# A change to a kernel

A Trainium2 kernel in raw Bass. Each change is traced through the code before it is run; then its result is given, and at the end why.

## The inputs

From the reference program:

~~~python
D_MODEL = 1024
BATCH = 1
SEQ = 512
DEPTH = 1
GRID_W = 64
CTX_LEN = 256
N_MOD = 6
DIFF_HEADS = 4
DIFF_DH = 64
DIFF_VD = 2 * DIFF_DH
ATTN_WIDTH = DIFF_HEADS * DIFF_VD
HY_WIDTH = D_MODEL - ATTN_WIDTH
HY_ORDER = 2
HY_DIRS = 2
HY_EMB_DIM = 33
HY_BANDS = (HY_EMB_DIM - 1) // 2
HY_FILTER_ORDER = 64
HY_DECAY_TARGET = 1e-2
HY_FAST_DECAY_PCT = 0.3
HY_SLOW_DECAY_PCT = 1.5
Q_COLS = DIFF_HEADS * 2 * DIFF_DH
K_COLS = Q_COLS
V_COLS = ATTN_WIDTH
HY_COLS = (HY_ORDER + 1) * HY_WIDTH
IN_COLS = Q_COLS + K_COLS + V_COLS + HY_COLS
MIX_WIDTH = ATTN_WIDTH + HY_WIDTH
D_FF = 2816
SHORT_CONV = 3
ROPE_BASE = 10000.0
QBLOCK = 128
EPS = 1e-6
F32 = jnp.float32
MEM_LEN = 256
MIX_WIDTH_2 = D_MODEL
HGRN_WIDTH = MIX_WIDTH_2 // 2
MLSTM_WIDTH = MIX_WIDTH_2 - HGRN_WIDTH
HGRN_HEADS = 4
HGRN_HEAD_DIM = HGRN_WIDTH // HGRN_HEADS
MLSTM_HEADS = 4
MLSTM_HEAD_DIM = MLSTM_WIDTH // MLSTM_HEADS
CONV_WIDTH = 5
XATTN_HEADS = 4
XATTN_HEAD_DIM = D_MODEL // XATTN_HEADS
CHUNK = 64
def setup_inputs(seed=0):
    out = dict(first_inputs(seed))
    for name, value in second_inputs(seed + 1).items():
        if name != "x":
            out[name + "_2"] = value
    return out
def setup_inputs(seed=0):
    import zlib
    import numpy as np
    out = dict(_drawn_inputs(seed))
    spreads = {}
    factors = {'norm_mix': 8.0,
     'norm_ffn': 8.0,
     'lam_q1': 8.0,
     'lam_k1': 8.0,
     'lam_q2': 3.715,
     'lam_k2': 24.747,
     'subln': 8.0,
     'hy_conv_b': 8.0,
     'hy_freq': 8.0,
     'hy_norm': 8.0,
     'ffn_conv_b': 8.0,
     'norm_xattn_2': 8.0,
     'norm_mem_2': 7.825,
     'hgrn_norm_2': 2.779,
     'mlstm_conv_b_2': 8.0,
     'mlstm_norm_2': 3.15,
     'norm_mlp_2': 6.518}
    for name, (base, spread) in spreads.items():
        noise = np.random.default_rng([zlib.crc32(name.encode()), seed]).standard_normal(out[name].shape)
        drawn = base * np.exp(spread * noise) if base else spread * noise
        out[name] = __import__('jax').numpy.asarray(drawn.astype(out[name].dtype))
    for name, factor in factors.items():
        out[name] = (out[name] * factor).astype(out[name].dtype)
    return out
~~~

## The kernel

This version passes the check below. Parts that the changes do not touch are left out, as marked.

~~~python
import math
from contextlib import ExitStack
import concourse.bass as bass
from concourse import mybir
import numpy as np
F32 = mybir.dt.float32
I32 = mybir.dt.int32
ALU = mybir.AluOpType
ACT = mybir.ActivationFunctionType
AX = mybir.AxisListType.X
P = 128
D = 1024
L = 512
CTX = 256
MEM = 256
KD = D // P
NT = L // P
# ... lines 18 to 32 left out
XH = 4
XD = D // XH
# ... lines 35 to 61 left out
XQ_STEPS = [4, 6, 9, 10]
# ... lines 63 to 69 left out
PROJECTIONS = ["hi", "mv", "mq", "hg", "mk", "mo"]
COLUMNS = {"hi": 3, "hg": 4, "mq": 5, "mk": 6, "mv": 7, "mo": 8}
# ... lines 72 to 257 left out
def two_blocks(nc, io, out_dram):
    tables = {n: nc.inline_tensor(v, name="table_" + n).ap() for n, v in transform_tables().items()}
    jobs = job_plan()
# ... lines 261 to 267 left out
    with ExitStack() as ctx:
        def sb(name, shape, dt=F32):
            return ctx.enter_context(nc.sbuf_tensor(name, shape, dt))
        sems = {}
        def sem(name):
            if name not in sems:
                sems[name] = ctx.enter_context(nc.semaphore(name))
            return sems[name]
# ... lines 276 to 303 left out
        PS = [ctx.enter_context(nc.psum_tensor(f"bank{b}", [P, 512], F32)) for b in range(8)]
        def word_of(a):
            return 512 * a + (GAP if a >= GAP_AT else 0)
        def tiles(a, n):
            return arena[:, word_of(a):word_of(a) + 512 * n].rearrange("p (a b) -> p a b", b=512)
        def parts(name, a, n):
            return nc.alloc_sbuf_tensor_at(name, [P, n, 512], R32, offset=arena_at + 4 * word_of(a))[:]
        def tile(a):
            return arena[:, word_of(a):word_of(a) + 512]
        def words(a, n):
            return arena[:, word_of(a):word_of(a) + n]
# ... lines 315 to 321 left out
        Kdft = tiles(62, 4)
        Bdft = words(56, 8 * 256).rearrange("p (f t) -> p f t", f=8)
        folded = words(12, 4 * 512).rearrange("p (c d t) -> p c d t", c=HC, d=2)
        ctxT = words(66, KD * CTX).rearrange("p (k t) -> p k t", k=KD)
        Kre = [tiles(16 + 9 * o, 4) for o in range(2)]
        Kim = [tiles(20 + 9 * o, 4) for o in range(2)]
        u = tiles(34, 12)
        Psum_f = [tiles(34, 4), tiles(42, 4)]
        Diff_f = [tiles(38, 4), tiles(52, 4)]
        raw = tiles(34, 4)
# ... lines 332 to 334 left out
        w4 = words(46, 2048)
        kall = words(46, HEADS * KEYS).rearrange("p (m t) -> p m t", m=HEADS)
        qT = tiles(52, 4)
        hc = words(52, KD * CTX).rearrange("p (k t) -> p k t", k=KD)
        delta = words(56, 2048)
        vall = tiles(56, 6)
        kc_rows = tiles(60, 2)
        posT, w123 = tile(60), tile(61)
        xin = tiles(0, 8)
        x_sq = tiles(16, 8)
        x_parts = tile(16)
        Zdft, Zdft_lo = (parts(f"dft_z_{n}", a, 4).rearrange("p a c -> p (a c)").rearrange("p (t f) -> p t f", t=2)
                         for n, a in (("hi", 4), ("lo", 8)))
        zt_hi = parts("zt_hi", 0, 4)
        zt_lo = [parts(f"zt_lo_{d}", a, 2) for d, a in enumerate((54, 60))]
        mix = tiles(62, 8)
        hx1 = tiles(70, 8)
        Y = tiles(70, 8)
# ... lines 353 to 359 left out
        wT = [tiles(66, 3), tiles(80, 3)]
        abuf = [words(8 + 3 * i, 2 * KEYS).rearrange("p (m t) -> p m t", m=2) for i in range(2)]
        obuf = tile(83)
        lam_in = words(80, 4 * DH).rearrange("p (a d) -> p a d", a=4)
        lam_prod = words(81, 2 * DH).rearrange("p (a d) -> p a d", a=2)
        x = tiles(70, 8)
        xb = tiles(62, 8)
        W_hi = parts("weights_hi", 0, 16).rearrange("p (s a) c -> p s (a c)", s=2)
        W_hi_in = {kind: parts("weights_hi_" + kind, a, 8).rearrange("p a c -> p (a c)")
                   for kind, a in (("k", 8), ("q", 62), ("v", 8), ("hy", 62))}
        hx1_lo, hx1_hi = parts("hx1_lo", 70, 8), parts("hx1_hi", 0, 8)
        hc_lo, hc_hi = (parts(n, a, 4).rearrange("p a c -> p (a c)").rearrange("p (k t) -> p k t", k=KD)
                        for n, a in (("hc_lo", 52), ("hc_hi", 78)))
        mix_lo, mix_hi = parts("mix_lo", 62, 8), parts("mix_hi", 46, 8)
        xn, xn_lo, xn_hi = tiles(48, 8), parts("xn_lo", 48, 8), parts("xn_hi", 58, 8)
        xq_in, xq_lo, xq_hi = tiles(70, 8), parts("xq_lo", 70, 8), parts("xq_hi", 48, 8)
        mlp_hi = parts("mlp_hi", 70, 8)
        ff_lo, ff_hi = parts("ff_lo", 16, FFH[0]), parts("ff_hi", 32, FFH[0])
        ffa = [tile(28 + n) for n in range(4)]
        hx = tiles(0, 8)
        hx_hi, hx_lo = parts("hx_hi", 62, 8), parts("hx2_lo", 0, 8)
        W_hi_in2 = [parts(f"weights_hi_in2_{a}", a, 8).rearrange("p a c -> p (a c)") for a in (46, 54)]
        q2, kf, kb, Fc, Gc = (words(a, 2048) for a in (8, 12, 16, 20, 24))
        lff, lfb = words(28, 2048), words(32, 2048)
        AB = [(words(28 + 4 * i, 1024), words(30 + 4 * i, 1024)) for i in range(2)]
        S = [words(36 + 5 * i, 2560) for i in range(2)]
        masks_f = words(40, len(LEVELS) * P).rearrange("p (n t) -> p n t", t=P)
        zbuf, ebuf = [tile(36), tile(37)], [tile(38), tile(39)]
        Vh = tiles(46, 4)
        mix2 = tiles(50, 8)
        mq, mk = tiles(58, 4), tiles(70, 4)
        VW = P + 1
        Vm = words(74, NT * HEADS * VW).rearrange("p (j h c) -> p j h c", j=NT, h=HEADS)
        mk_raw = tiles(54, 4)
        wgate = words(44, 1024).rearrange("p (k c) -> p k c", k=KD)
        wgate_hi, wgate_lo = (parts("wgate_" + n, a, 2).rearrange("p a c -> p (a c)").rearrange("p (k c) -> p k c", k=KD)
                              for n, a in (("hi", 82), ("lo", 44)))
        xg_hi = parts("xg_hi", 54, 8)
        xg_lo = [parts("xg_lo_26", 26, 6)[:, k, :] for k in range(6)] + [parts("xg_lo_14", 14, 2)[:, k, :] for k in range(2)]
# ... lines 399 to 407 left out
        m_t, m_h = tile(29), [tile(28), tile(30)]
        m_diag = [tile(18), tile(19)]
        br_rows = [[tile(8 + 2 * h + d) for d in range(2)] for h in range(HEADS - 1)]
        limits = words(22, NT * 64).rearrange("p (t r) -> p t r", r=64)
        TILE_PAIRS = (((0, 1), (2, 3)), ((3, 2), (1, 0)))
        S2_f, S2_b = tiles(32, 4), [tiles(66, 4), tiles(36, 4)]
        def S2(h, d):
            return S2_b[h % 2] if d else S2_f
# ... lines 416 to 428 stand in the diff
        relu = [tile(a) for a in range(58, 62)]
        rsq = [tile(80), tile(81)]
        psum_full = sem("psum_full")
        psum_free = [sem(f"psum_free{b}") for b in range(8)]
        w_landed = [sem("w_landed0"), sem("w_landed1")]
        sq_ready, sq_used, sq_added = sem("sq_ready"), sem("sq_used"), sem("sq_added")
        rstd_ready, normed = sem("rstd_ready"), sem("normed")
        def full(eng, name):
            eng.wait_ge(psum_full, jobs[name] + 1)
            return PS[jobs[name] % 8]
        def done(eng, name):
            eng.wait_ge(psum_full, jobs[name] + 1)
        def free(ins, name):
            ins.then_inc(psum_free[jobs[name] % 8], 1)
# ... lines 443 to 456 left out
        high_parts = {n: [parts(f"weights_hi_in2_{n}_{a}", a, 4) for a in homes] for n, homes in HIGH_HOMES.items()}
# ... lines 458 to 467 left out
        low_parts = {key: parts(f"weights_lo_{key[0]}_{key[1]}", a, 8).rearrange("p a c -> p (a c)") for key, a in LOW_TILES.items()}
# ... lines 469 to 494 left out
        def near_count(hp, lev):
            return len(LEVELS) * hp + LEVELS.index(lev) + 1
# ... lines 497 to 501 left out
        def rows(w, c0, n):
            return w[:, c0:c0 + n].rearrange("(k p) c -> p k c", p=P)
        @block.sync
        def _(sp):
# ... lines 506 to 526 left out
            def slab(kind, n, w, c0):
# ... lines 528 to 534 left out
                put(s, k8(s), rows(w, c0, 512))
# ... lines 536 to 545 left out
            load(tiles(82, 2), io["rope"].rearrange("(a p) t -> p a t", p=P), "rope")
# ... lines 547 to 598 left out
            for n in range(RING + 1, 9):
                c0 = 512 * COLUMNS[PROJECTIONS[n - 3]]
                for m in range(HC):
                    done(sp, f"{PROJECTIONS[n - 4]}_{m}")
                    sp.dma_start(ring_columns("in2", n, m)[0], rows(io["w_in_2"], c0 + P * m, P)).then_inc(sem(f"ld_columns{m}"), 16)
# ... lines 604 to 640 left out
        def _(pe):
# ... lines 642 to 692 left out
            def mm3(ps, lh, ll, rh, rl, start, stop):
                mm(ps, lh, rh, start=start, stop=False)
                mm(ps, lh, rl, start=False, stop=False)
                return mm(ps, ll, rh, start=False, stop=stop)
# ... lines 697 to 974 left out
            def up_jobs(half, u_, i, first=False):
# ... lines 976 to 979 left out
                if u_ == 0:
# ... lines 981 to 984 left out
                    together([PS[n % 8] for n in js], hi, lo, (xn_hi, xn_lo), lambda k: pe.wait_ge(x_hi, operand_no["ffn", k] + 1),
# ... lines 986 to 1221 left out
            for m in range(4):
                split_product(f"out2_{4 + m}", w, m, "mix2", (mix2_hi, mix2_lo))
                if m == 0:
                    norm_sum("norm_mem", MEM)
# ... lines 1226 to 1231 left out
            for n in range(2):
                w = split_slab("xv", n)
                for t in range(2):
                    token_product(f"xv_{n}_{t}", t, "mem", hm_hi, hm_lo, w)
                if n == 0:
                    for g in range(4):
                        ps = begin(f"xk_{g}")
# ... lines 1239 to 1246 left out
            for g in range(4):
                evicted(pe, f"xk_{g}")
            for n in range(2):
                for t in range(2):
                    evicted(pe, f"xv_{n}_{t}")
            def probs_T(h, t):
                pe.wait_ge(sem("p_ready"), NT * h + t + 1)
                ps = begin(f"xt_{h}_{t}")
# ... lines 1255 to 1264 left out
                    for m, ps in enumerate(out3_banks):
                        for part in w:
                            mm(ps[:], part[:, k, P * m:P * m + P], ao_hi[:, k, :], start=k == KD // 2 and part is w[0], stop=False)
            for n in range(XH * NT + 2):
                if n < XH * NT:
                    h, t = divmod(n, NT)
                    if t == 0:
                        for k in range(2):
# ... lines 1273 to 1279 stand in the diff
                    probs_T(h, t)
                for m, k0, k1 in XQ_PARTS.get(n, ()):
                    ps = begin(f"xq_{4 + m}") if k1 == KD else open_bank(f"xq_{4 + m}")
                    c = slice(P * m, P * m + P)
                    for k in range(k0, k1):
                        operand("xa", k)
                        ins = mm3(ps[:], w_xq[0][:, k, c], w_xq[1][:, k, c], xq_hi[:, k, :], xq_lo[:, k, :], k == 0, k == KD - 1)
                    if k1 == KD:
                        end(ins)
                for m, k0, k1 in XO_PARTS.get(n, ()):
                    w = split_half("xo", 0)
                    ps = begin(f"out3a_{m}") if k1 == KD // 2 else open_bank(f"out3a_{m}")
                    c = slice(P * m, P * m + P)
                    for k in range(k0, k1):
                        operand("ao", k)
                        ins = mm3(ps[:], w[0][:, k, c], w[1][:, k, c], ao_hi[:, k, :], ao_lo[:, k, :], k == 0, k == KD // 2 - 1)
                    if k1 == KD // 2:
                        end(ins)
                if n >= XH * NT:
                    out3_high([KD // 2 + n - XH * NT])
                if n >= 2:
                    if t == NT - 1:
                        for t in range(NT):
                            evicted(pe, f"xt_{h}_{t}")
# ... lines 1304 to 1311 stand in the diff
                for k in range(KD // 2, KD - 2):
                    operand("ao", k)
                    mm(ps[:], w[0][:, k, P * m:P * m + P], ao_lo[:, k, :], start=False, stop=False)
            out3_high(range(2 * (XH - 1), KD))
            for m, ps in enumerate(out3_banks):
                for k in range(KD - 2, KD):
                    operand("ao", k)
                    ins = mm(ps[:], w[0][:, k, P * m:P * m + P], ao_lo[:, k, :], start=False, stop=k == KD - 1)
# ... lines 1320 to 1325 left out
            def mlp_part(first, q):
                for n in range(4):
# ... lines 1328 to 1331 left out
                    if n == 0:
# ... lines 1333 to 1335 left out
                        together([PS[j % 8] for j in js], hi, lo, (mlp_hi, xn_lo), lambda k: pe.wait_ge(x_hi, operand_no["mlp", k] + 1),
# ... lines 1337 to 1340 left out
                    for m, j in enumerate(js):
                        c = slice(P * m, P * m + P)
                        pe.wait_ge(psum_free[j % 8], j // 8 + 2 * first + 2 * q)
                        for k in range(KD):
                            if n == 2 and m == 0:
                                pe.wait_ge(sem("sq_lo"), k + 1 + MH * first + MH * q)
                            ins = mm3(PS[j % 8][:], wh[:, k, c], wl[:, k, c], xh[:, k, :], xl[:, k, :], k == 0, k == KD - 1)
# ... lines 1348 to 1355 left out
        def _(act):
            A = nc.scalar.activation
            def copy(out, name, src):
                full(act, name)
                free(A(out, src, ACT.Copy), name)
            def log_exp_tables():
                act.preload_act_table_set("natural_log_exp_and_others")
            def split_w(kind, n, halves=(0, 1)):
# ... lines 1364 to 1367 left out
                for i in halves:
                    s_, a, b = slab_halves(kind, n)[i]
                    A(high_half(kind, n, i), W[:, s_, a:b], ACT.Copy).then_inc(w_hi, 1)
            def split_columns(n, m):
# ... lines 1372 to 1378 left out
                A(hi, w, ACT.Copy).then_inc(sem("columns_hi"), 1)
            def split_x(dst, src, bias=None):
                f = ACT.Copy if bias is None else ACT.Identity
# ... lines 1382 to 1394 left out
            def norm_squares(name, src, width=L, before=None):
                at = norm_names.index(name)
# ... lines 1397 to 1402 left out
            def norm_factor(name, width=L, features=D):
# ... lines 1404 to 1407 left out
                free(A(rstd[:, 0:width], ps[:, 0:width], ACT.Ln, scale=1.0 / features, bias=eps[:]), name)
                evicted(act, name)
                A(rstd[:, 0:width], rstd[:, 0:width], ACT.Exp, scale=-0.5).then_inc(rstd_ready, 1)
            def norm_stat(name, src, width=L, features=D, before=None):
# ... lines 1412 to 1426 left out
            def mod_rows_out(s):
                if s in (8, 9):
                    done(act, f"modc_{s - 2}")
                copy(mod_row[s % 2], f"mod_{s}", PS[jobs[f"mod_{s}"] % 8][:])
# ... lines 1431 to 1433 left out
            def decays(o):
                for i in range(8 * o, 8 * o + 8):
                    if i == 2:
                        full(act, "x_parts")
                        free(A(x_parts, PS[jobs["x_parts"] % 8][:], ACT.Copy, scale=1.0 / 32), "x_parts")
                    if i == 6:
                        norm_factor("norm_x")
                    if i == 10:
                        copy(mod_row[0], "mods_0", PS[jobs["mods_0"] % 8][:])
# ... lines 1443 to 1447 left out
            def spectrum_out(o, c, m):
                dst = (Kre if c == "re" else Kim)[o]
                copy(dst[:, m, :], f"KE{c}_{o}_{m}", PS[jobs[f"KE{c}_{o}_{m}"] % 8][:])
# ... lines 1451 to 1525 left out
            def split_hyena(n, m):
# ... lines 1527 to 1533 left out
                A(hi, w, ACT.Copy).then_inc(sem("hy_columns_hi"), 1)
# ... lines 1535 to 1550 left out
            for o in range(2):
                if o:
                    mod_rows_out(11)
                for t in range(NT):
                    if o:
                        done(act, "Zim_0_3")
                    A(zt_hi[:, t, :], full(act, f"zt_{o}_{t}")[:], ACT.Copy).then_inc(sem("zt_hi"), 1)
# ... lines 1558 to 1580 left out
            def gelu_tiles(half, i, u_, following):
# ... lines 1582 to 1584 left out
                if following is None:
                    s = slabs["up", n0][0] + u_ + 1
                    act.wait_ge(w_landed[s % 2], landings(s) + 32 * i)
                    for a_, b_ in ((0, 2048), (2048, 4096)):
                        A(W_hi[:, s % 2, a_:b_], W[:, s % 2, a_:b_], ACT.Copy).then_inc(w_hi, 1)
                elif following:
                    split_w(*following)
                for n in (2 * u_, 2 * u_ + 1):
# ... lines 1593 to 1601 left out
                    A(f, PS[ja % 8][:], ACT.Identity, scale=w("ffn_conv_w", FK), bias=w("ffn_conv_b", 0)).then_inc(sem("ff_mid"), 1)
                    act.wait_ge(psum_free[ja % 8], ja // 8 + 1 + i)
                    A(f, f, ACT.Gelu).then_inc(sem("ff_gelu"), 1)
                for n in (2 * u_, 2 * u_ + 1):
# ... lines 1606 to 1609 left out
                    A(o, ffa[n % 4], ACT.Copy).then_inc(sem("ff_hi"), 1)
            for half in range(2):
# ... lines 1612 to 1617 left out
                if half:
                    act.wait_ge(sem("ld_wgate"), 64)
                    done(act, "down_7")
                    A(wgate_hi, wgate, ACT.Copy).then_inc(sem("wgate_hi"), 1)
# ... lines 1622 to 1627 left out
            for k in range(KD):
# ... lines 1629 to 1635 left out
                A(xg_hi[:, k, :], x[:, k, :], ACT.Copy, scale=gain_mix2[:, k:k + 1]).then_inc(x_hi, 1)
# ... lines 1637 to 1643 left out
            A(r_mix, r_mix, ACT.Ln, scale=1.0 / D, bias=eps[:]).then_inc(sem("mix2_log"), 1)
# ... lines 1645 to 1685 left out
            def far_out(h):
# ... lines 1687 to 1692 left out
                A(s[:, :, 128:256], pv[:, 0], ACT.Copy).then_inc(sem("far256"), 1)
# ... lines 1694 to 1741 left out
            def projection_out(n, kind, m):
# ... lines 1743 to 1753 left out
                if kind in ("mq", "mk"):
                    o, c0 = (mq, 0) if kind == "mq" else (mk, HC)
# ... lines 1756 to 1758 left out
                    A(o[:, m, :], raw_[:, m, :], ACT.Identity, scale=pc("mlstm_conv_w_2", 16 + c0 + m),
                      bias=pc("mlstm_conv_b_2", c0 + m)).then_inc(sem("conv_mid"), 1)
# ... lines 1761 to 1764 left out
            def forget_logs():
                act.wait_ge(sem("far_decay_B"), 2)
                A(m_e[0:64, :], zg[64:128, :], ACT.Abs).then_inc(sem("g_act"), 1)
                A(m_ig[0:64, :], zg[0:64, :], ACT.Copy).then_inc(sem("g_act"), 1)
                A(m_lf[0:64, :], zg[64:128, :], ACT.Copy).then_inc(sem("g_act"), 1)
# ... lines 1770 to 1773 left out
            for n, kind in enumerate(PROJECTIONS):
                for m in range(HC):
# ... lines 1776 to 1787 left out
                    for n_, i in SPLIT_AT.get((n, m), ()):
                        if n_ < RING:
                            split_w("in2", n_, (i,))
                        else:
                            split_columns(n_, i)
# ... lines 1793 to 1802 left out
                if n % 3 == 2:
                    hp = n // 3
                    for h in (2 * hp, 2 * hp + 1):
# ... lines 1806 to 1810 left out
                        copy(ho_buf[h % 2], f"ho_{h}", PS[jobs[f"ho_{h}"] % 8][:])
# ... lines 1812 to 1823 left out
            free(A(acol[:, 0:256], ps[:, 0:256], ACT.Copy), "acol")
            evicted(act, "acol")
            A(acol[:, 256:512], acol[:, 0:256], ACT.Copy, scale=-1.0).then_inc(sem("acol_minus"), 1)
            def decay(h, d, c):
# ... lines 1828 to 1841 left out
                if h:
                    for n, j in enumerate(order):
                        own = slice(P * j, P * j + P)
# ... lines 1845 to 1851 left out
                for n, j in enumerate(order):
                    b = slice(P * j, P * j + P)
                    c0 = 256 + 64 * j + row
                    A(m_diag[d][:, P * n:P * n + P], ps[:, b], ACT.Relu, scale=-1.0, bias=acol[:, c0:c0 + 1]).then_inc(sem("D_relu"), 1)
# ... lines 1856 to 1860 left out
                free(ins, name)
                act.wait_ge(sem("D_relu"), 4 * (d + 1))
                A(m_diag[d], m_diag[d], ACT.Exp, scale=-1.0).then_inc(sem("D_diag"), 1)
            def forward_scaled(h):
                if h >= 2:
                    done(act, f"ht_{h - 2}")
                for p, pair in enumerate(TILE_PAIRS[0]):
                    ps = full(act, f"num_{h}_f_{p}")
                    act.wait_ge(sem("den_inverse"), 2 * h + p + 1)
                    for i in pair:
                        ins = A(m_h[h % 2][:, P * i:P * i + P], ps[:, VW * (i % 2):VW * (i % 2) + P], ACT.Copy, scale=stat[:, h % 2, i:i + 1])
                    free(ins, f"num_{h}_f_{p}")
# ... lines 1873 to 1918 left out
            norm_stat("norm_mem", lambda k: memT[:, k, :], MEM)
            first, n = norms["norm_mem"]
            for k in range(n):
                act.wait_ge(normed, first + k + 1)
                split_x(hm_hi[:, k, :], hm[:, k, :])
            split_w("xk", 0)
            norm_squares("norm_xa", lambda k: xb[:, k, :], before=lambda k: evicted(act, f"out2_{k}"))
            for n in range(2):
                split_w(*(("xk", 1) if n == 0 else ("xv", 0)))
                if n:
                    norm_factor("norm_xa")
                for t in range(2):
                    copy(xk_rows[:, t, 512 * n:512 * n + 512], f"xkt_{n}_{t}", PS[jobs[f"xkt_{n}_{t}"] % 8][:])
            first = norms["norm_xa"][0]
# ... lines 1933 to 1955 stand in the diff
                    act.wait_ge(sem("xmax"), n + 1)
                    if n >= 2:
                        done(act, f"xt_{(n - 2) // NT}_{(n - 2) % NT}")
                        act.wait_ge(sem("p_ready"), n - 1)
                    ps = full(act, name)
                    A(pbuf[n % 2][:, 0:MEM], ps[:, 0:MEM], ACT.Exp, bias=stat[:, n % 2, 1:2], scale=XD ** -0.5,
                      accum_out=stat[:, n % 2, 2:3]).then_inc(psum_free[jobs[name] % 8], 1)
                if n >= 3 and (n - 3) % NT == NT - 1:
# ... lines 1964 to 1967 left out
                if 2 <= n < XH * NT + 2:
                    probs_out(*divmod(n - 2, NT))
                if n - 1 in XQ_STEPS:
                    queries_out(4 + XQ_STEPS.index(n - 1))
# ... lines 1972 to 1974 left out
            def high_mlp(k):
                A(mlp_hi[:, k, :], xb[:, k, :], ACT.Copy, scale=pc("norm_mlp_2", k)).then_inc(x_hi, 1)
# ... lines 1977 to 1987 left out
            def mlp_part(q, last):
                for n in range(4):
                    if not (last and n == 3):
                        s = s0 + n + 1
                        act.wait_ge(w_landed[s % 2], landings(s) + 64 * q)
                        for a, b in ((0, 2048), (2048, 4096)):
                            A(W_hi[:, s % 2, a:b], W[:, s % 2, a:b], ACT.Copy).then_inc(w_hi, 1)
# ... lines 1995 to 2004 left out
        def _(dve):
# ... lines 2006 to 2011 left out
            def rstd_is(name):
                dve.wait_ge(rstd_ready, [n_ for n_ in norms if n_ not in ("norm_mix2", "norm_mid")].index(name) + 1)
# ... lines 2014 to 2020 left out
            def split_w(kind, n, halves=(0, 1)):
                no = split_no[kind, n]
                for i in halves:
                    s, a, b = slab_halves(kind, n)[i]
                    dve.wait_ge(w_hi, 2 * no + i + 1)
                    V.tensor_tensor(low(kind, n)[:, a:b], W[:, s, a:b], high_half(kind, n, i).bitcast(F32), ALU.subtract).then_inc(w_lo, 1)
            def split_columns(n, m):
                dve.wait_ge(sem("columns_hi"), HC * (n - RING) + m + 1)
                w, hi, lo = ring_columns("in2", n, m)
                V.tensor_tensor(lo, w, hi.bitcast(F32), ALU.subtract).then_inc(sem("columns_lo"), 1)
            def split_x(name, k, lo, value, hi, shift=None):
                dve.wait_ge(x_hi, operand_no[name, k] + 1)
                if shift is None:
                    ins = V.tensor_tensor(lo, value, hi.bitcast(F32), ALU.subtract)
                else:
                    ins = V.scalar_tensor_tensor(lo, value, shift, hi.bitcast(F32), ALU.add, ALU.subtract)
# ... lines 2037 to 2044 left out
            def sine_argument(n):
                ps = full(dve, f"h{n + 1}")
                free(V.tensor_scalar(sin_u[:, 0:256], ps[:, 0:256], hy_par[:, n:n + 1], fq, ALU.add, ALU.mult), f"h{n + 1}")
# ... lines 2048 to 2050 left out
                link(V.tensor_scalar(sin_n[:, 0:256], sin_n[:, 0:256], MAGIC, None, ALU.subtract))
# ... lines 2052 to 2055 left out
            def spectrum_pair(o, c, m):
# ... lines 2057 to 2060 left out
                if c == "re":
                    V.tensor_tensor(k[:, 2 + m, :], k[:, m, :], ps[:], ALU.subtract)
                else:
                    V.tensor_tensor(k[:, 2 + m, :], ps[:], k[:, m, :], ALU.subtract)
                free(V.tensor_tensor(k[:, m, :], k[:, m, :], ps[:], ALU.add), name)
            def mod_column(s):
                ps = full(dve, f"modc_{s}")
                b = pc("b_mod", 4 * s, 4).unsqueeze(2).to_broadcast([P, 4, 1])
                free(V.tensor_tensor(mod[:, 4 * s:4 * s + 4, 0:1], ps[:, 0:8].rearrange("p (m c) -> p m c", c=2)[:, :, 0:1], b, ALU.add), f"modc_{s}")
            def first_mod_columns():
# ... lines 2071 to 2077 left out
                free(ins, "modc_0")
# ... lines 2079 to 2218 left out
            for n in range(HEADS * NT):
# ... lines 2220 to 2226 left out
                for columns_ in HY_SPLITS.get(n, ()):
                    dve.wait_ge(sem("hy_columns_hi"), HC * (columns_[0] - 1) + columns_[1] + 1)
                    w, hi, lo = ring_columns("hy", *columns_)
                    V.tensor_tensor(lo, w, hi.bitcast(F32), ALU.subtract).then_inc(sem("hy_columns_lo"), 1)
# ... lines 2231 to 2239 left out
            def fold(o, c):
# ... lines 2241 to 2245 left out
                V.tensor_tensor(folded[:, c, 1, :], z[:, 0:256], z[:, 511:255:-1], ALU.subtract).then_inc(sem("fold_done"), 1)
# ... lines 2247 to 2250 left out
            for o in range(2):
# ... lines 2252 to 2259 left out
                for m in range(HC):
# ... lines 2261 to 2274 left out
                    if m == HC - 1:
                        dve.wait_ge(sem("spec"), 2 * (HC * o + m + 1))
                        V.tensor_tensor(Y[:, m, :], Y[:, m, :], ta, ALU.subtract).then_inc(sem("y_last"), 1)
# ... lines 2278 to 2315 left out
            def gate_tiles(half, i, u_, following):
# ... lines 2317 to 2319 left out
                if following is None:
                    s, no = slabs["up", n0][0] + u_ + 1, split_no["up", n0] + u_ + 1
                    for e, (a_, b_) in enumerate(((0, 2048), (2048, 4096))):
                        dve.wait_ge(w_hi, 2 * no + e + 1 + 4 * i)
                        V.tensor_tensor(W_lo[:, s % 2, a_:b_], W[:, s % 2, a_:b_], W_hi[:, s % 2, a_:b_].bitcast(F32),
                                        ALU.subtract).then_inc(w_lo, 1)
                else:
                    split_w(*following)
                for n in (2 * u_, 2 * u_ + 1):
# ... lines 2329 to 2335 left out
                    V.scalar_tensor_tensor(f[:, 1:L], PS[ja % 8][:, 0:L - 1], w(0), f[:, 1:L], ALU.mult, ALU.add).then_inc(sem("ff_tap"), 1)
                    dve.wait_ge(sem("ff_tap"), t0 + n + 1 + 4 * i)
                    V.scalar_tensor_tensor(f[:, 0:L - 1], PS[ja % 8][:, 1:L], w(2 * FK), f[:, 0:L - 1], ALU.mult, ALU.add).then_inc(psum_free[ja % 8], 1)
                    dve.wait_ge(psum_full, jb + 1 + 8 * i)
                    dve.wait_ge(sem("ff_gelu"), t0 + n + 1 + 4 * i)
                    V.tensor_tensor(f, f, PS[jb % 8][:], ALU.mult).then_inc(psum_free[jb % 8], 1)
                for n in (2 * u_, 2 * u_ + 1):
# ... lines 2343 to 2346 left out
                    V.tensor_tensor(lo, f, hi.bitcast(F32), ALU.subtract).then_inc(sem("ff_lo"), 1)
            def gained_low(k):
                dve.wait_ge(x_hi, operand_no["xg", k] + 1)
                V.scalar_tensor_tensor(xg_lo[k], x[:, k, :], gain_mix2[:, k:k + 1], xg_hi[:, k, :].bitcast(F32),
                                       ALU.mult, ALU.subtract).then_inc(x_lo, 1)
            def half_out(kind, half, gain, after):
                for m in range(KD):
# ... lines 2354 to 2363 left out
                    if half and m == 1:
                        dve.wait_ge(sem("wgate_hi"), 1)
                        V.tensor_tensor(wgate_lo, wgate, wgate_hi.bitcast(F32), ALU.subtract).then_inc(sem("wgate_lo"), 1)
# ... lines 2367 to 2450 left out
            def exponents(hp, lev):
# ... lines 2452 to 2459 left out
                V.tensor_tensor(Ar, Gr, ref(Gc, 1, hp, lev), ALU.subtract).then_inc(sem("EA_ready"), 1)
                V.tensor_tensor(Bl, ref(Gc, 1, hp, lev), Gl, ALU.subtract)
                V.tensor_tensor(Br, Fr, ref(Fc, 0, hp, lev), ALU.subtract).then_inc(sem("EB_ready"), 1)
# ... lines 2463 to 2502 left out
            def convolution(kind, m):
                r_, o, c0 = (mk, mq, 0) if kind == "mq" else (mk_raw, mk, HC)
                w = [pc("mlstm_conv_w_2", 8 * i + c0 + m) for i in range(5)]
                dve.wait_ge(sem("conv_mid"), c0 + m + 1)
# ... lines 2507 to 2577 left out
            link(V.scalar_tensor_tensor(m_lf[0:64, :], m_lf[0:64, :], 0.0, m_e[0:64, :], ALU.min, ALU.subtract))
            one = ones[:, 0:1]
            done(dve, "lv_3_512_1")
            def scans(out, src, op):
                for d in range(2):
                    r = slice(32 * d, 32 * d + 32)
# ... lines 2584 to 2588 left out
            V.tensor_tensor(m_a[0:64, :], m_ig[0:64, :], m_F[0:64, :], ALU.subtract).then_inc(sem("gate_a"), 1)
# ... lines 2590 to 2599 left out
            def head_scores(h, d, c):
                if h > d:
                    done(dve, f"num_{h - 1 - d}_{c}_1")
                for n, j in enumerate(range(NT) if d == 0 else range(NT - 1, -1, -1)):
# ... lines 2604 to 2617 left out
                    else:
                        if n == 0:
                            dve.wait_ge(sem("S_ready"), NT * (h + 1))
                        free(ins, f"g_{h}_{j}")
# ... lines 2622 to 2632 left out
            def directions_added(h):
                for p, pair in enumerate(TILE_PAIRS[1]):
                    link(head_limit(h, 1, p))
                    name = f"num_{h}_b_{p}"
                    ps = PS[jobs[name] % 8]
# ... lines 2638 to 2641 left out
                    free(ins, name)
# ... lines 2643 to 2646 left out
            def lstm_out(h):
# ... lines 2648 to 2650 left out
                free(V.scalar_tensor_tensor(g, ps[:], pc("mlstm_norm_2", h), g, ALU.mult, ALU.mult), f"ht_{h}")
# ... lines 2652 to 2655 left out
            free(V.tensor_copy(limits, ps[:, 0:64 * NT].rearrange("p (t r) -> p t r", r=64)), "gcol")
# ... lines 2657 to 2689 left out
            def residual(kind, tiles_):
                for m in tiles_:
                    ps = full(dve, f"{kind}_{m}")
                    free(V.tensor_tensor(xb[:, m, :], ps[:], xb[:, m, :], ALU.add), f"{kind}_{m}")
# ... lines 2694 to 2696 left out
            normalise("norm_mem", lambda k: memT[:, k, :], lambda k: pc("norm_mem_2", k), lambda k: hm[:, k, :], MEM)
            for k in range(KD):
                split_x("mem", k, hm_lo[:, k, :], hm[:, k, :], hm_hi[:, k, :])
            split_w("xk", 0)
            residual("out2", [5, 6, 7])
            split_w("xk", 1)
            split_w("xv", 0)
            for m in range(KD):
                evicted(dve, f"out2_{m}")
# ... lines 2706 to 2717 stand in the diff
                    k = 2 * h + e
                    dve.wait_ge(x_hi, operand_no["ao", k] + 1)
                    free(V.tensor_tensor(ao_lo[:, k, :], ps[:], ao_hi[:, k, :].bitcast(F32), ALU.subtract), f"xo_{h}_{e}")
            def memory_max(n):
                st = stat[:, n % 2, :]
                ps = full(dve, f"xs_{n // NT}_{n % NT}")
                if n >= 2:
                    dve.wait_ge(sem("p_ready"), n - 1)
                link(V.reduce_max(st[:, 0:1], ps[:, 0:MEM], AX))
                V.tensor_scalar(st[:, 1:2], st[:, 0:1], -(XD ** -0.5), None, ALU.mult).then_inc(sem("xmax"), 1)
            memory_max(0)
# ... lines 2729 to 2734 stand in the diff
                    residual("out3a", [XO_FIRST.index(n)])
                st = stat[:, n % 2, :]
                evicted(dve, f"xs_{n // NT}_{n % NT}")
                link(V.reciprocal(st[:, 3:4], st[:, 2:3]))
                V.tensor_scalar(pbuf[n % 2][:, 0:MEM], pbuf[n % 2][:, 0:MEM], st[:, 3:4], None, ALU.mult).then_inc(sem("p_ready"), 1)
# ... lines 2740 to 2745 stand in the diff
                    evicted(dve, f"out3_{k}")
                    dve.wait_ge(x_hi, operand_no["mlp", k] + 1)
                    V.scalar_tensor_tensor(xn_lo[:, k, :], xb[:, k, :], pc("norm_mlp_2", k), mlp_hi[:, k, :].bitcast(F32),
                                           ALU.mult, ALU.subtract).then_inc(x_lo, 1)
            for m in range(4):
                evicted(dve, f"out3a_{m}")
            residual("out3", [0, 1, 2, 3, 4])
            low_mlp([0, 1, 2, 3])
# ... lines 2754 to 2762 left out
            def mlp_part(q, last):
                for n in range(4):
# ... lines 2765 to 2767 left out
                    if not (last and n == 3):
                        s = s0 + n + 1
                        for e, (a, b) in enumerate(((0, 2048), (2048, 4096))):
                            dve.wait_ge(w_hi, 2 * (w0 + n + 1) + e + 1 + 8 * q)
                            V.tensor_tensor(W_lo[:, s % 2, a:b], W[:, s % 2, a:b], W_hi[:, s % 2, a:b].bitcast(F32),
                                            ALU.subtract).then_inc(w_lo, 1)
                    if n < 2:
                        for m in range(4 * n, 4 * n + 4):
                            j = j0 + m
                            dve.wait_ge(psum_full, j + 1 + 16 * q)
                            V.scalar_tensor_tensor(relu[m % 4], PS[j % 8][:], 0.0, rstd[:], ALU.max, ALU.mult).then_inc(psum_free[j % 8], 1)
# ... lines 2779 to 2782 left out
                            V.tensor_tensor(sq_lo[:, m, :], rsq[m % 2], sq_hi[:, m, :].bitcast(F32), ALU.subtract).then_inc(sem("sq_lo"), 1)
# ... lines 2784 to 2786 left out
            def part_out(q, m):
                j = j0 + MH + m
                dve.wait_ge(psum_full, j + 1 + 16 * q)
                V.tensor_tensor(xb[:, m, :], PS[j % 8][:], xb[:, m, :], ALU.add).then_inc(psum_free[j % 8], 1)
# ... lines 2791 to 2797 left out
        def _(pool):
# ... lines 2799 to 2815 left out
            for i in range(KD * len(SUMMED_MODS)):
                s, k = divmod(i, KD)
# ... lines 2818 to 2825 left out
            def spectrum_sums(o):
                for m in range(HC - 1):
                    ta, tb = hyt[m % 2]
                    pool.wait_ge(sem("spec"), 2 * (HC * o + m + 1))
                    G.tensor_tensor(Y[:, m, :], Y[:, m, :], ta, ALU.subtract).then_inc(sem("y_added"), 1)
# ... lines 2831 to 2835 left out
            def split_half(kind, n, e):
                s, a, b = slab_halves(kind, n)[e]
                pool.wait_ge(w_hi, 2 * split_no[kind, n] + e + 1)
                G.tensor_tensor(W_lo[:, s, a:b], W[:, s, a:b], W_hi[:, s, a:b].bitcast(F32), ALU.subtract).then_inc(w_lo, 1)
# ... lines 2840 to 2859 left out
            load(tiles(82, 2), io["bias_rows"].partition_broadcast(P).rearrange("p (a t) -> p a t", a=2), "bias_rows")
# ... lines 2861 to 2865 left out
            for h in range(HEADS):
                for d in range(2):
                    for n, j in enumerate(range(NT) if d == 0 else range(NT - 1, -1, -1)):
                        own, at = slice(P * j, P * j + P), slice(P * n, P * n + P)
# ... lines 2870 to 2883 left out
            load(memT, io["memT"].rearrange("(k p) t -> p k t", p=P), "mem")
# ... lines 2885 to 2973 left out
~~~

## The check

Each version is built for the chip and then run in the instruction-level simulator with its race detector on. The run must end, and the outputs must be finite and agree with the reference within bounds. A version can fail by a data race, a semaphore race, a deadlock, NaN or inf, wrong values, a read of memory that it has not written, or a refusal by the build. The simulator fills memory that was never written with NaN and refuses most reads of bytes that still belong to an earlier tile.

## Change 1, to the kernel above

~~~diff
--- before.py
+++ after.py
@@ -416,13 +416,16 @@
         tri = words(40, 2 * P).rearrange("p (d t) -> p d t", d=2)
         ceiling = tile(40)[:, 2 * P:4 * P].rearrange("p (d t) -> p d t", d=2)
         mix2_lo, mix2_hi = parts("mix2_lo", 50, 8), parts("mix2_hi", 42, 8)
-        memT, hm, kmem = (words(a, KD * MEM).rearrange("p (k t) -> p k t", k=KD) for a in (16, 20, 28))
+        memT, hm = (words(a, KD * MEM).rearrange("p (k t) -> p k t", k=KD) for a in (16, 20))
+        kmem_hi = parts("kmem_hi", 28, 4).rearrange("p h (k t) -> p h k t", k=2)
+        kmem_lo = [parts(f"kmem_lo_{h}", a, 1).rearrange("p a (k t) -> p (a k) t", k=2) for h, a in enumerate((56, 57, 80, 81))]
         hm_lo, hm_hi = (parts(n, a, 4).rearrange("p a c -> p (a c)").rearrange("p (k t) -> p k t", k=KD)
                         for n, a in (("hm_lo", 20), ("hm_hi", 24)))
-        vmem = words(32, 2 * D).rearrange("p (t e) -> p t e", t=2)
-        qx = tiles(36, 8)
+        vmem_hi, vmem_lo = (parts(n, a, 4).rearrange("p a c -> p (a c)").rearrange("p (t e) -> p t e", t=2)
+                            for n, a in (("vmem_hi", 32), ("vmem_lo", 58)))
+        qx_hi, qx_lo = parts("qx_hi", 36, 4), parts("qx_lo", 40, 4)
         xk_rows = words(58, 2 * D).rearrange("p (t e) -> p t e", t=2)
-        pT = tiles(44, 2)
+        pT_hi, pT_lo = parts("pT_hi", 44, 2), [parts(f"pT_lo_{n}", a, 1).rearrange("p a c -> p (a c)") for n, a in enumerate((79, 82))]
         pbuf = [tile(46), tile(47)]
         ao_lo, ao_hi = parts("ao_lo", 24, 8), parts("ao_hi", 16, 8)
         sq_lo, sq_hi = parts("sq_lo", 16, MH), parts("sq_hi", 32, MH)
@@ -1273,7 +1276,9 @@
                             evicted(pe, f"xq_{2 * h + k}")
                     ps = begin(f"xs_{h}_{t}")
                     for k in range(2):
-                        ins = mm(ps[:, 0:MEM], qx[:, 2 * h + k, P * t:P * t + P], kmem[:, 2 * h + k, :], start=k == 0, stop=k == 1)
+                        q = (2 * h + k) % 4
+                        c = slice(P * t, P * t + P)
+                        ins = mm3(ps[:, 0:MEM], qx_hi[:, q, c], qx_lo[:, q, c], kmem_hi[:, h, k, :], kmem_lo[h][:, k, :], k == 0, k == 1)
                     end(ins)
                 if n >= 2:
                     h, t = divmod(n - 2, NT)
@@ -1304,8 +1309,8 @@
                         for e in range(2):
                             ps = begin(f"xo_{h}_{e}")
                             for n_ in range(2):
-                                c0 = XD * h + P * e
-                                ins = mm(ps[:], vmem[:, n_, c0:c0 + P], pT[:, n_, :], start=n_ == 0, stop=n_ == 1)
+                                c = slice(XD * h + P * e, XD * h + P * e + P)
+                                ins = mm3(ps[:], vmem_hi[:, n_, c], vmem_lo[:, n_, c], pT_hi[:, n_, :], pT_lo[n_], n_ == 0, n_ == 1)
                             end(ins)
             w = split_slab("xo", 0)
             for m, ps in enumerate(out3_banks):
@@ -1933,23 +1938,23 @@
             for n in range(2):
                 split_w(*(("xv", 1) if n == 0 else ("xq", 0)))
                 for t in range(2):
-                    copy(vmem[:, t, 512 * n:512 * n + 512], f"xv_{n}_{t}", PS[jobs[f"xv_{n}_{t}"] % 8][:])
+                    A(vmem_hi[:, t, 512 * n:512 * n + 512], full(act, f"xv_{n}_{t}")[:], ACT.Copy).then_inc(sem("vmem_hi"), 1)
                 if n == 0:
                     for g in range(4):
-                        copy(kmem[:, 2 * g:2 * g + 2, :], f"xk_{g}", PS[jobs[f"xk_{g}"] % 8][:].rearrange("p (m t) -> p m t", m=2))
+                        A(kmem_hi[:, g], full(act, f"xk_{g}")[:].rearrange("p (m t) -> p m t", m=2), ACT.Copy).then_inc(sem("kmem_hi"), 1)
                 for k in range(4 * n, 4 * n + 4):
                     act.wait_ge(normed, first + k + 1)
                     split_x(xq_hi[:, k, :], xq_in[:, k, :])
             def queries_out(m):
-                copy(qx[:, m, :], f"xq_{m}", PS[jobs[f"xq_{m}"] % 8][:])
+                A(qx_hi[:, m % 4, :], full(act, f"xq_{m}")[:], ACT.Copy).then_inc(sem("qx_hi"), 1)
             split_w("xq", 1)
             for m in range(4):
                 queries_out(m)
             def probs_out(h, t):
                 if h:
                     done(act, f"xo_{h - 1}_1")
-                copy(pT[:, :, P * t:P * t + P], f"xt_{h}_{t}",
-                     PS[jobs[f"xt_{h}_{t}"] % 8][:, 0:MEM].rearrange("p (j t) -> p j t", j=2))
+                A(pT_hi[:, :, P * t:P * t + P], full(act, f"xt_{h}_{t}")[:, 0:MEM].rearrange("p (j t) -> p j t", j=2),
+                  ACT.Copy).then_inc(sem("pT_hi"), 1)
             for n in range(XH * NT + 3):
                 if n < XH * NT:
                     name = f"xs_{n // NT}_{n % NT}"
@@ -2706,12 +2711,46 @@
             done(dve, "xkt_1_1")
             normalise("norm_xa", lambda k: xb[:, k, :], lambda k: pc("norm_xattn_2", k), lambda k: xq_in[:, k, :])
             split_w("xv", 1)
+            def values_low(n):
+                for t in range(2):
+                    name = f"xv_{n}_{t}"
+                    c = slice(512 * n, 512 * n + 512)
+                    ps = full(dve, name)
+                    dve.wait_ge(sem("vmem_hi"), 2 * n + t + 1)
+                    if n == 0 and t == 0:
+                        done(dve, "xk_3")
+                    free(V.tensor_tensor(vmem_lo[:, t, c], ps[:], vmem_hi[:, t, c].bitcast(F32), ALU.subtract), name)
+            def keys_low(h):
+                ps = full(dve, f"xk_{h}")
+                dve.wait_ge(sem("kmem_hi"), h + 1)
+                free(V.tensor_tensor(kmem_lo[h], ps[:].rearrange("p (k t) -> p k t", k=2), kmem_hi[:, h].bitcast(F32), ALU.subtract), f"xk_{h}")
+            def queries_low(m):
+                ps = full(dve, f"xq_{m}")
+                dve.wait_ge(sem("qx_hi"), m + 1)
+                free(V.tensor_tensor(qx_lo[:, m % 4, :], ps[:], qx_hi[:, m % 4, :].bitcast(F32), ALU.subtract), f"xq_{m}")
+            def probs_low(h, t):
+                name = f"xt_{h}_{t}"
+                c = slice(P * t, P * t + P)
+                ps = full(dve, name)
+                dve.wait_ge(sem("pT_hi"), NT * h + t + 1)
+                for n in range(2):
+                    if n == 0:
+                        V.tensor_tensor(pT_lo[n][:, c], ps[:, 0:P], pT_hi[:, n, c].bitcast(F32), ALU.subtract).then_inc(sem("pT_lo"), 1)
+                    else:
+                        dve.wait_ge(sem("pT_lo"), NT * h + t + 1)
+                        free(V.tensor_tensor(pT_lo[n][:, c], ps[:, P:2 * P], pT_hi[:, n, c].bitcast(F32), ALU.subtract), name)
+            values_low(0)
             for k in range(4):
                 split_x("xa", k, xq_lo[:, k, :], xq_in[:, k, :], xq_hi[:, k, :])
             split_w("xq", 0)
+            for h in range(XH):
+                keys_low(h)
             for k in range(4, KD):
                 split_x("xa", k, xq_lo[:, k, :], xq_in[:, k, :], xq_hi[:, k, :])
+            values_low(1)
             split_w("xq", 1)
+            for m in range(4):
+                queries_low(m)
             def heads_low(h):
                 for e in range(2):
                     ps = full(dve, f"xo_{h}_{e}")
@@ -2729,6 +2768,10 @@
             for n in range(XH * NT):
                 if n >= NT and n % NT == 2:
                     heads_low(n // NT - 1)
+                if n >= 2:
+                    probs_low(*divmod(n - 2, NT))
+                if n - 1 in XQ_STEPS:
+                    queries_low(4 + XQ_STEPS.index(n - 1))
                 if n + 1 < XH * NT:
                     memory_max(n + 1)
                 if n in XO_FIRST:
@@ -2740,6 +2783,8 @@
                 if n in XO_SPLITS:
                     slab_, half = XO_SPLITS[n]
                     split_w("xo", slab_, (half,))
+            for t in (2, 3):
+                probs_low(XH - 1, t)
             heads_low(XH - 1)
             def low_mlp(ks):
                 for k in ks:
~~~

### Trace

1. Hunks in order.
 - Declarations: `kmem` becomes `kmem_hi` (28-31) and `kmem_lo` (56, 57, 80, 81). `vmem` becomes `vmem_hi` (32-35) and `vmem_lo` (58-61). `qx` becomes `qx_hi` (36-39) and `qx_lo` (40-43), each a ring of four. `pT` becomes `pT_hi` (44-45) and `pT_lo` (79, 82).
 - PE: the `xs` and `xo` products become `mm3`.
 - ACT: four evictions write only the high part, incrementing `vmem_hi`, `kmem_hi`, `qx_hi`, `pT_hi` and no longer freeing the bank.
 - DVE: `values_low`, `keys_low`, `queries_low`, `probs_low` subtract from the same bank and free it. They are placed before the loop, inside it, and after it (`for t in (2, 3)`).

2. Shapes. `kmem_hi` is [P,4,2,256], so `kmem_hi[:, g]` is [P,2,256], matching the rearranged bank. `kmem_lo[h]` is [P,1,512] viewed as [P,2,256]. `pT_lo[n]` is [P,512], and `[:, c]` is 128 wide against `ps[:, 0:P]` and `ps[:, P:2 * P]`. `vmem_lo` is [P,2,1024]. Each subtraction has one PSUM input and one SBUF input, within the Trainium skill's PSUM rule that VectorE takes at most one tensor from PSUM. The matmuls write 256 or 512 columns, within a bank. These operands close.

3. Can ACT and DVE read one bank together? The skill's PSUM page makes two engines in one bank and quadrant a collision, reads included. `values_low` waits `vmem_hi` at 2n+t+1: 1, 2, 3, 4, matching ACT's order xv_0_0 to xv_1_1. `keys_low` waits 1..4. `queries_low` waits m+1, with m running 0..7 in ACT order. `probs_low` waits 4h+t+1, 1 to 16. Each count has one incrementing engine in that same order, so ACT has finished the bank before DVE starts.

4. Does each freed bank still get exactly one increment? ACT's `copy` supplied it before; now the last DVE subtraction does, and the new ACT lines contain no `free`. In `probs_low` the n=1 write frees, after `dve.wait_ge(sem("pT_lo"), NT * h + t + 1)`, so the n=0 write is complete too. PE's `evicted` on xk, xv, xq and xt therefore implies both parts are written before the matching `mm3`.

5. Do `vmem_lo` writes hit `xk_rows`, also 58-61? PE reads those rows in the xk jobs after xv_0. The line `if n == 0 and t == 0: done(dve, "xk_3")` holds the first write until the last read is finished. Later writes follow on DVE. It closes.

6. Does `kmem_lo` at 56 and 57 hit `mix2_lo` (50-57)? Its readers are the out2 matmuls, before xk on PE, and `keys_low` waits for xk. The skill's TensorE page gives in-order matmul completion, so this orders them. `xq_hi` ends at 55 and `xq_lo` at 77. Tiles 80 and 81 are reused as `rsq` only in the MLP. Tiles 79 and 82 carry `hc_hi`, rope and gate data from earlier phases. Some maps and LOW_TILES lines are left out, so tenants there cannot be fully listed; no printed line shows a live one.

7. Does the ring of four overwrite queries still wanted? Head 0 uses slots 0,1 at n=0..3; head 1 uses 2,3 at n=4..7. `XQ_STEPS` gives m=4 at ACT step 5, by which `full(act, name)` has seen xs_1_1, after xs_0_3. m=5 comes at step 7. m=6 comes at step 10, after xs_2_1 and so after xs_1_3; m=7 at 11. DVE writes after ACT for each m. PE's next readers, n=8 and n=12, wait for xq_4,5 and xq_6,7. The ring is safe.

8. Does this make a cycle with PE? At DVE step 7, `queries_low(5)` stands before `memory_max(8)`, so xq_5 is freed before DVE waits for xs_8. At step 11, `queries_low(7)` stands before `memory_max(12)`. ACT at those steps needs only xmax from the preceding DVE step. No cycle.

9. Probabilities, by steps. DVE step 2 wants pT_hi=1: ACT step 2 needs xmax 3 (DVE step 1), p_ready 1 (DVE step 0), and xt_0_0 from PE step 2. At step 5 PE does xs_5 and xt_0_3, then waits for eviction before xo_0. ACT step 5 writes pT_hi to 4, and DVE step 5 does `probs_low(0,3)` before `memory_max(6)`, so PE proceeds. At step 6 `heads_low(0)` waits for xo_0 and ACT's high part; its ACT block precedes `probs_out` and needs no DVE step 6 work. Steps 10 and 14 have the same form. In the tail, `probs_low(3,2)` and `(3,3)` run before `heads_low(3)`, matching PE steps 16 and 17.

10. Could a later bank release stall PE? xt_{n-2} is freed at DVE step n, which needs nothing from PE beyond step n's xs and xt, besides jobs already issued. Opening a bank waits for a job eight earlier, already issued. At n=16 the out3 banks may wait on xt_3_1 and out3a_3; DVE frees these in step 15 without PE's out3 work. The plan lines are left out.

11. Before the loop: DVE splits xv slab 1 before `values_low(0)`, so PE is not starved. ACT writes vmem_hi and kmem_hi for n=0 before the xa high parts that DVE then awaits. `values_low(1)` needs xv_1, whose weights are ready. `queries_low(0..3)` follows `split_w("xq", 1)`, which ACT issues before `queries_out`.

12. Is `pT_hi`/`pT_lo` overwritten too early? For h=1 ACT waits `done(act, "xo_0_1")`; DVE waits for that ACT write, so xo_0's reads precede both. Likewise `ao_lo` tiles 28-31 (heads 2 and 3) fall after kmem heads 0-1 are finished, or after all scores.

13. Weighing: the riskiest new access is `vmem_lo` over `xk_rows`, closed by `done(dve, "xk_3")`, with the four-slot query ring next. Residual doubt is the left-out tile tenants and job plan. Numerically, three-term products keep more than one rounded product would. The forecast is a pass.

Verdict before the run: it passes the check (chance of passing: 84 in 100).

### Result

The version passed the check.

## Why change 1 passed

A near version deadlocked:

~~~text
DeadlockException: Deadlock detected!
simulate(): machine quiescent with 6 timeline(s) still parked — deadlock:
  Core 0: DVE waits for PE, PE waits for DVE.
  The program has branches, so an instruction said to be still to come may never run.
  Core 0: DVE is stuck at I-12689 (EventSemaphore, just before kernel.py:2765): psum_full (Sem100) is 464 and must be >= 465. PE I-6264 (Matmult, kernel.py:699) would add 1, but comes 6 instructions after I-6258, where PE is stuck; 71 more instructions would add to it.
[cut]
~~~

From that version to this one:

~~~diff
--- before.py
+++ after.py
@@ -2771,4 +2771,6 @@
                 if n >= 2:
                     probs_low(*divmod(n - 2, NT))
+                if n - 1 in XQ_STEPS:
+                    queries_low(4 + XQ_STEPS.index(n - 1))
                 if n + 1 < XH * NT:
                     memory_max(n + 1)
@@ -2779,6 +2781,4 @@
                 link(V.reciprocal(st[:, 3:4], st[:, 2:3]))
                 V.tensor_scalar(pbuf[n % 2][:, 0:MEM], pbuf[n % 2][:, 0:MEM], st[:, 3:4], None, ALU.mult).then_inc(sem("p_ready"), 1)
-                if n - 1 in XQ_STEPS:
-                    queries_low(4 + XQ_STEPS.index(n - 1))
                 if n in XO_SPLITS:
                     slab_, half = XO_SPLITS[n]
~~~

The fragile place is where DVE frees the late query banks. ACT's `queries_out` used to free each bank through `copy`. Now the release is the `free(...)` in DVE's `queries_low`, so its position among DVE's waits matters.

In the PE loop, `evicted(pe, f"xq_{2 * h + k}")` stands before the scores of each head's first tile. `XQ_STEPS` is [4, 6, 9, 10], so query 5 falls in DVE step 7. In that step `memory_max(8)` waits for xs_2_0, and PE does not begin xs_2_0 until xq_4 and xq_5 are evicted. This version runs `queries_low` ahead of `memory_max(n + 1)`, so the release comes first. Step 11 has the same shape, with query 7 ahead of `memory_max(12)`.

The near version put `queries_low` after the `pbuf` scaling. Its message has DVE parked on `psum_full`, 464 against 465, just before the `link(V.reduce_max(...))` line of `memory_max`. PE is parked six instructions before the matmul that would increment it. Six matmuls are two `mm3` calls, one score job, so the pair is likely xs_2_0 against xq_5; the message does not name the jobs.

The rule comes from the code and the message: an in-order engine must not wait for a job that itself waits for a release still ahead on that engine.

The trace in hindsight. Step 8 decided it: it found the xq_5 and xq_7 releases standing before `memory_max(8)` and `memory_max(12)`, the order the near version breaks.

Step 8's "needs only xmax from the preceding DVE step" is too narrow if read as all that ACT waits for. ACT at step n also waits for `p_ready` at n-1, met in DVE step n-2, and for PE's xt, xs and xq jobs and, in `probs_out`, the previous head's xo job. The added DVE need is already met, so the conclusion stands.

Step 6 on tile tenants and step 10 on bank opening rest on left-out lines, as does step 9's claim about the partly unprinted ACT block at step 6. The result settles these for the simulator. The simulator pass does not settle behaviour on a chip; that is not run.

To carry over. When a PSUM bank's release moves from one engine to another, check each wait ahead of it on the new engine: none may need a job that the other side starts only after that release.
